# A change to a kernel

A Trainium2 kernel in Tile. Each change is traced through the code before it is run; then its result is given, and at the end why.

## The inputs

From the reference program:

~~~python
D_MODEL = 1024
BATCH = 1
SEQ = 1024
DEPTH = 2
N_MIXERS = 2
HG_HEADS = 8
HG_DK = D_MODEL // HG_HEADS
HG_DV = D_MODEL // HG_HEADS
HG_KDIM = HG_HEADS * HG_DK
HG_VDIM = HG_HEADS * HG_DV
HG_CHUNK = 64
N_HGRN = (DEPTH + 1) // 2
LRU_WIDTH = D_MODEL
LRU_BLOCKS = 4
LRU_BW = LRU_WIDTH // LRU_BLOCKS
CONV_WIDTH = 4
LRU_C = 8.0
N_LRU = DEPTH // 2
D_FF = ((8 * D_MODEL // 3 + 255) // 256) * 256
EPS = 1e-6
kernel_name = "hgrn2_rglru_interleaved_trunk"
_drawn_inputs = setup_inputs
def setup_inputs(seed: int = 0) -> dict:
    key = jax.random.key(seed)
    ks = jax.random.split(key, 24)
    f32 = jnp.float32
    D = D_MODEL
    def nrm(k, shape, fan_in):
        return jax.random.normal(k, shape, f32) * (fan_in ** -0.5)
    x = jax.random.normal(ks[0], (BATCH, SEQ, D), f32)
    norm_mix = 1.0 + 0.02 * jax.random.normal(ks[1], (DEPTH, D), f32)
    norm_ffn = 1.0 + 0.02 * jax.random.normal(ks[2], (DEPTH, D), f32)
    norm_final = 1.0 + 0.02 * jax.random.normal(ks[3], (D,), f32)
    hgrn_w_in = nrm(ks[4], (N_HGRN, D, 2 * HG_KDIM + 2 * HG_VDIM), D)
    hgrn_lb = 0.1 * jax.random.normal(ks[5], (N_HGRN + 1, HG_KDIM), f32)
    hgrn_norm = 1.0 + 0.02 * jax.random.normal(ks[6], (N_HGRN, HG_DV), f32)
    hgrn_w_out = nrm(ks[7], (N_HGRN, HG_VDIM, D), HG_VDIM)
    lru_w_in = nrm(ks[8], (N_LRU, D, 2 * LRU_WIDTH), D)
    lru_conv_w = nrm(ks[9], (N_LRU, CONV_WIDTH, LRU_WIDTH), CONV_WIDTH)
    lru_conv_b = 0.01 * jax.random.normal(ks[10], (N_LRU, LRU_WIDTH), f32)
    lru_wa = nrm(ks[11], (N_LRU, LRU_BLOCKS, LRU_BW, LRU_BW), LRU_BW)
    lru_ba = 0.01 * jax.random.normal(ks[12], (N_LRU, LRU_WIDTH), f32)
    lru_wx = nrm(ks[13], (N_LRU, LRU_BLOCKS, LRU_BW, LRU_BW), LRU_BW)
    lru_bx = 0.01 * jax.random.normal(ks[14], (N_LRU, LRU_WIDTH), f32)
    a0 = jax.random.uniform(ks[15], (N_LRU, LRU_WIDTH), f32, 0.9, 0.999)
    s = a0 ** (1.0 / LRU_C)
    lru_lambda = jnp.log(s) - jnp.log1p(-s)
    lru_w_out = nrm(ks[16], (N_LRU, LRU_WIDTH, D), LRU_WIDTH)
    ffn_w_in = nrm(ks[17], (DEPTH, D, 2 * D_FF), D)
    ffn_w_out = nrm(ks[18], (DEPTH, D_FF, D), D_FF)
    return {"x": x, "norm_mix": norm_mix, "norm_ffn": norm_ffn, "norm_final": norm_final,
            "hgrn_w_in": hgrn_w_in, "hgrn_lb": hgrn_lb, "hgrn_norm": hgrn_norm, "hgrn_w_out": hgrn_w_out,
            "lru_w_in": lru_w_in, "lru_conv_w": lru_conv_w, "lru_conv_b": lru_conv_b,
            "lru_wa": lru_wa, "lru_ba": lru_ba, "lru_wx": lru_wx, "lru_bx": lru_bx,
            "lru_lambda": lru_lambda, "lru_w_out": lru_w_out,
            "ffn_w_in": ffn_w_in, "ffn_w_out": ffn_w_out}
def setup_inputs(seed=0):
    import zlib
    import numpy as np
    out = dict(_drawn_inputs(seed))
    spreads = {}
    factors = {'norm_ffn': 2.933,
     'norm_final': 27.164,
     'hgrn_lb': 6.736,
     'hgrn_norm': 4.136,
     'lru_ba': 200.0,
     'lru_bx': 64.0,
     'lru_conv_b': 8.0,
     'lru_wa': 3.044}
    for name, (base, spread) in spreads.items():
        noise = np.random.default_rng([zlib.crc32(name.encode()), seed]).standard_normal(out[name].shape)
        drawn = base * np.exp(spread * noise) if base else spread * noise
        out[name] = __import__('jax').numpy.asarray(drawn.astype(out[name].dtype))
    for name, factor in factors.items():
        out[name] = (out[name] * factor).astype(out[name].dtype)
    return out
~~~

## The kernel

This version passes the check below.

~~~python
from contextlib import ExitStack
import concourse.bass as bass
import concourse.tile as tile
from concourse import mybir
from concourse.masks import make_identity
from concourse._compat import with_exitstack
F32 = mybir.dt.float32
F32R = mybir.dt.float32r
I32 = mybir.dt.int32
U8 = mybir.dt.uint8
AF = mybir.ActivationFunctionType
ALU = mybir.AluOpType
P = 128
H = 512
EPS = 1e-6
GELU_C = 0.7978845608028654
N_ST, N_BC, N_OUT = 7000.0, 3000.0, 1500.0
G_LV, G_PK, G_PU, G_PO, LAG = 1300.0, 1000.0, 1500.0, 5500.0, 1000.0
@with_exitstack
def tile_trunk(
    ctx: ExitStack,
    tc: tile.TileContext,
    x: bass.AP,
    norm_mix: bass.AP,
    norm_ffn: bass.AP,
    norm_final: bass.AP,
    hgrn_w_in: bass.AP,
    hgrn_lb: bass.AP,
    hgrn_norm: bass.AP,
    hgrn_w_out: bass.AP,
    lru_w_in: bass.AP,
    lru_conv_w: bass.AP,
    lru_conv_b: bass.AP,
    lru_wa: bass.AP,
    lru_ba: bass.AP,
    lru_wx: bass.AP,
    lru_bx: bass.AP,
    lru_lambda: bass.AP,
    lru_w_out: bass.AP,
    ffn_w_in: bass.AP,
    ffn_w_out: bass.AP,
    out: bass.AP,
    stop: int = 99,
):
    nc = tc.nc
    _, S, D = x.shape
    KT = D // P
    NHALF = S // H
    CPH = H // P
    DFF = ffn_w_out.shape[1]
    NH = hgrn_w_in.shape[2] // (4 * P)
    NB = lru_wa.shape[1]
    cp = ctx.enter_context(tc.tile_pool(name="const", bufs=1))
    sp = ctx.enter_context(tc.tile_pool(name="work", bufs=2))
    ps = ctx.enter_context(tc.tile_pool(name="psum", bufs=8, space=bass.MemoryType.PSUM))
    dp = ctx.enter_context(tc.tile_pool(name="spill", bufs=1, space=bass.MemoryType.DRAM))
    keep = tc.keep_in_program_order
    fix = [True]
    def ordered(f):
        def g(*args, **kwargs):
            ins = f(*args, **kwargs)
            return keep(ins) if fix[0] else ins
        return g
    tt = ordered(nc.vector.tensor_tensor)
    ts = ordered(nc.vector.tensor_scalar)
    stt = ordered(nc.vector.scalar_tensor_tensor)
    vcopy = ordered(nc.vector.tensor_copy)
    act = ordered(nc.scalar.activation)
    dma = ordered(nc.sync.dma_start)
    mm = nc.tensor.matmul
    BUFS = {"slab": 57, "raw": 3, "whi": 6, "wlo": 6, "F": 1}
    def t2k(tag, name, dtype=F32):
        return sp.tile([P, H], dtype, tag=tag, name=name, bufs=BUFS.get(tag, 2))
    def slab(name, dtype=F32):
        return t2k("slab", name, dtype)
    def psb(name):
        return ps.tile([P, H], F32, tag="p", name=name, bufs=8)
    def pe(ins):
        return keep(ins)
    ident = cp.tile([P, P], F32, name="ident")
    make_identity(nc, ident[:])
    ones = cp.tile([P, P], F32, name="ones")
    nc.vector.memset(ones[:], 1.0)
    identi = cp.tile([P, P], U8, name="identi")
    nc.vector.tensor_copy(identi[:], ident[:])
    masks = {}
    for m in (1, 2, 4, 8, 16, 32):
        mf = t2k("D", f"mf{m}")[:, :P]
        nc.gpsimd.memset(mf, 0.0)
        v = mf.rearrange("p (b h m) -> p b h m", h=2, m=m)[:, :, 1, :]
        nc.gpsimd.memset(v, 1.0)
        nb = P // (2 * m)
        nc.gpsimd.affine_select(
            out=v, in_=v, pattern=[[-2 * m, nb], [0, m]], compare_op=ALU.is_ge, fill=0.0, base=0, channel_multiplier=1
        )
        nc.gpsimd.affine_select(
            out=v, in_=v, pattern=[[2 * m, nb], [0, m]], compare_op=ALU.is_ge, fill=0.0, base=m - 1, channel_multiplier=-1
        )
        mi = cp.tile([P, P], U8, name=f"mask{m}")
        nc.gpsimd.tensor_copy(mi[:], mf)
        masks[m] = mi
    xT = [cp.tile([P, S], F32, name=f"xT{d}") for d in range(KT)]
    def half_of(d, half):
        return xT[d][:, half * H : (half + 1) * H]
    ss0 = [cp.tile([P, CPH, 2], F32, name=f"ss0_{half}") for half in range(NHALF)]
    xr = {}
    def load_x(half):
        for j in range(D // H):
            for i in range(CPH):
                t0 = half * H + i * P
                xr[half, i, j] = slab(f"xr{half}_{i}_{j}")
                dma(xr[half, i, j][:], x[0, t0 : t0 + P, j * H : (j + 1) * H])
    def turn_x(half, ds, copy):
        for d in ds:
            pt = psb(f"ptx{half}_{d}")
            dj = (d * P) % H
            for i in range(CPH):
                pe(nc.tensor.transpose(pt[:, i * P : (i + 1) * P], xr[half, i, d * P // H][:, dj : dj + P], ident[:]))
            copy(half_of(d, half), pt[:])
    def square_x(half, i, j):
        junk = t2k("A", f"junk{half}_{i}_{j}")
        act(junk[:], xr[half, i, j][:], AF.Square, accum_out=ss0[half][:, i, j : j + 1])
    def factors_x(half):
        st = sp.tile([P, CPH], F32, tag="st0", name=f"st0_{half}")
        tt(st[:], ss0[half][:, :, 0], ss0[half][:, :, 1], ALU.add)
        return rsqrt(f"n0{half}", st[:], 1.0 / D, CPH)
    def split(name, src, tag="slab", lo_engine=None):
        hi = t2k({"slab": "slab", "w": "whi"}[tag], f"hi_{name}", F32R)
        lo = t2k({"slab": "slab", "w": "wlo"}[tag], f"lo_{name}", F32R)
        act(hi[:], src, AF.Copy)
        (lo_engine.tensor_tensor if lo_engine else tt)(lo[:], src, hi[:], ALU.subtract)
        return hi, lo
    def load(name, src, shape):
        raw = sp.tile(shape, F32, tag="raw", name=f"raw_{name}", bufs=BUFS["raw"])
        dma(raw[:], src)
        return raw
    def w_cols(name, w, c0, tag="w"):
        raw = load(name, w[:, c0 : c0 + P].rearrange("(k p) f -> p k f", p=P), [P, KT, P])
        res = []
        for j in range(KT // 4):
            hi, lo = split(f"{name}_{j}", raw[:, 4 * j : 4 * j + 4, :].rearrange("p k f -> p (k f)"), tag)
            res += [(hi[:, k * P : (k + 1) * P], lo[:, k * P : (k + 1) * P]) for k in range(4)]
        return res
    def w_row(name, w, r):
        raw = load(name, w[r : r + P, :], [P, D])
        res = []
        for j in range(D // H):
            hi, lo = split(f"{name}_{j}", raw[:, j * H : (j + 1) * H], "w")
            res += [(hi[:, k * P : (k + 1) * P], lo[:, k * P : (k + 1) * P]) for k in range(4)]
        return res
    clock = [0.0]
    jobs, cores = [], []
    def step(c):
        try:
            c[1] = clock[0] + next(c[0])
        except StopIteration:
            (cores if c in cores else jobs).remove(c)
    def tick(ns):
        clock[0] += ns
        for c in jobs[:]:
            if c[1] <= clock[0]:
                step(c)
        for c in cores[:2]:
            if c[1] <= clock[0] and (c is cores[0] or cores[0][2]["tail"]):
                step(c)
    def start(gen):
        c = [gen, clock[0]]
        jobs.append(c)
        return c
    def finish(c):
        while c in jobs:
            step(c)
    def gemm(pt, ops, first=True, last=True, skip=False, ns=648):
        n = len(ops)
        for i, ((wh, wl), (xh, xl)) in enumerate(ops):
            st = (first and i == 0, last and i == n - 1)
            pe(mm(pt, wh, xh, start=st[0], stop=False, skip_group_check=skip))
            pe(mm(pt, wh, xl, start=False, stop=False, skip_group_check=skip))
            pe(mm(pt, wl, xh, start=False, stop=st[1], skip_group_check=skip))
            tick(ns)
    def rsqrt(name, src, scale, n):
        m = sp.tile([P, n], F32, tag="rs_m", name=f"rm_{name}")
        ts(m[:], src, scale, EPS, ALU.mult, ALU.add)
        yi = sp.tile([P, n], I32, tag="rs_i", name=f"ri_{name}")
        ts(yi[:], m[:].bitcast(I32), -0.5, 1597463007.0, ALU.mult, ALU.add)
        y = yi[:].bitcast(F32)
        for it in range(3):
            a = sp.tile([P, n], F32, tag="rs_a", name=f"ra_{name}_{it}")
            yn = sp.tile([P, n], F32, tag="rs_y", name=f"ry_{name}_{it}")
            tt(a[:], y, y, ALU.mult)
            stt(a[:], a[:], -0.5, m[:], ALU.mult, ALU.mult)
            stt(yn[:], a[:], 1.5, y, ALU.add, ALU.mult)
            y = yn[:]
        return y
    def norm_stats(name, half):
        acc = t2k("u", f"acc_{name}")
        act(acc[:], half_of(0, half), AF.Square)
        for d in range(1, KT):
            sq = t2k("A", f"sq_{name}_{d}")
            act(sq[:], half_of(d, half), AF.Square)
            tt(acc[:], acc[:], sq[:], ALU.add)
        yield N_ST
        st = psb(f"st_{name}")
        for i in range(CPH):
            pe(mm(st[:, i : i + 1], acc[:, i * P : (i + 1) * P], ones[:, 0:1], start=True, stop=True))
        return rsqrt(name, st[:, :CPH], 1.0 / D, CPH)
    def row_scale(name, rs):
        dg = sp.tile([P, CPH, P], F32, tag="slab", name=f"dg_{name}", bufs=BUFS["slab"])
        tt(
            dg[:],
            ident[:].unsqueeze(1).to_broadcast([P, CPH, P]),
            rs.unsqueeze(2).to_broadcast([P, CPH, P]),
            ALU.mult,
        )
        yield N_BC
        bc = psb(f"bc_{name}")
        for i in range(CPH):
            pe(mm(bc[:, i * P : (i + 1) * P], ones[:], dg[:, i, :], start=True, stop=True))
        return bc
    hn = {}
    def norm_half(name, wname, wi, half, rs=None):
        nm = f"{name}{half}"
        if rs is None:
            rs = yield from norm_stats(nm, half)
        bc = yield from row_scale(nm, rs)
        hn[half] = []
        for d in range(KT):
            h = slab(f"hf_{nm}_{d}")
            stt(h[:], half_of(d, half), pc(wname, wi * KT + d), bc[:], ALU.mult, ALU.mult)
            hi, lo = split(f"hn_{nm}_{d}", h[:], lo_engine=nc.gpsimd if d % 2 else None)
            hn[half].append((hi[:], lo[:]))
            yield 0.0
    sops = {}
    def norm_strassen(name, wname, wi, half):
        nm = f"{name}{half}"
        rs = yield from norm_stats(nm, half)
        bc = yield from row_scale(nm, rs)
        K2 = KT // 2
        def normed(d):
            h = slab(f"hs_{nm}_{d}")
            stt(h[:], half_of(d, half), pc(wname, wi * KT + d), bc[:], ALU.mult, ALU.mult)
            return h
        if half == 0:
            sops["f"] = []
            for d in range(KT):
                h = normed(d)
                sops["f"].append(h)
                key = "11" if d < K2 else "21"
                sops.setdefault(key, []).append(split(f"b_{nm}_{d}", h[:], lo_engine=nc.gpsimd if d % 2 else None))
            return
        b11, b21 = sops["f"][:K2], sops["f"][K2:]
        b12, b22, t3 = [], [], []
        sops["t2"] = []
        for j in range(K2):
            b12.append(normed(j))
            b22.append(normed(K2 + j))
            t = slab(f"t3_{nm}_{j}")
            tt(t[:], b22[j][:], b12[j][:], ALU.subtract)
            t3.append(t)
            t = slab(f"t2_{nm}_{j}")
            tt(t[:], t3[j][:], b11[j][:], ALU.add)
            sops["t2"].append(split(f"t2_{nm}_{j}", t[:], lo_engine=nc.gpsimd))
            tt(b11[j][:], b12[j][:], b11[j][:], ALU.subtract)
            tt(b21[j][:], t[:], b21[j][:], ALU.subtract)
        for k, v in (("t1", b11), ("t3", t3), ("t4", b21), ("22", b22)):
            sops[k] = [
                split(f"{k}_{nm}_{j}", v[j][:], lo_engine=nc.gpsimd if j % 3 == 1 else None) for j in range(K2)
            ]
    def hn_ops(ws, half):
        return list(zip(ws, hn[half]))
    def add_x(d, half, po):
        xs = half_of(d, half)
        tt(xs, xs, po[:], ALU.add)
    def lower_bounds():
        lbm, lb0, lb1, omlb = small("lbm"), small("lb0"), small("lb1"), small("omlb")
        tt(lbm[:], pcs("lb", 0, KT), pcs("lb", KT, KT), ALU.max)
        tt(lb0[:], pcs("lb", 0, KT), lbm[:], ALU.subtract)
        tt(lb1[:], pcs("lb", KT, KT), lbm[:], ALU.subtract)
        act(lb0[:], lb0[:], AF.Exp)
        act(lb1[:], lb1[:], AF.Exp)
        tt(lb0[:], lb0[:], lb1[:], ALU.add)
        nc.vector.reciprocal(lb0[:], lb0[:])
        tt(omlb[:], lb1[:], lb0[:], ALU.mult)
        return omlb
    def hgrn(norms, after):
        w_in, w_out = hgrn_w_in[0], hgrn_w_out[0]
        KD = NH * P
        omlb = lower_bounds()
        ats = [sp.tile([P, CPH, P], F32, tag="slab", name=f"at{i}", bufs=BUFS["slab"]) for i in range(2)]
        for a in ats:
            nc.gpsimd.memset(a[:], 0.0)
        n_at = [0]
        state = {}
        def core(h, half, hd, qt, ft, kt, gt, vt, sink, flags):
            nm = f"{h}_{half}"
            ct = lambda a, c: a[:, c * P : (c + 1) * P]
            at = ats[n_at[0] % 2]
            n_at[0] += 1
            lv = psb(f"lv0_{nm}")
            for c in range(CPH):
                pe(mm(ct(lv, c), ct(kt, c), ct(qt, c), start=True, stop=True))
            nc.vector.copy_predicated(
                at[:], identi[:].unsqueeze(1).to_broadcast([P, CPH, P]), lv[:].rearrange("p (c t) -> p c t", t=P)
            )
            qp = t2k("D", f"qp_{nm}")
            tt(qp[:], qt[:], ft[:], ALU.mult)
            yield G_LV
            Tt = t2k("F", f"T_{nm}")
            T, off, m = ft[:], 0, 1
            while m < P:
                lv = psb(f"lv{m}_{nm}")
                if m < 64:
                    for c in range(CPH):
                        pe(mm(ct(lv, c), ct(kt, c), ct(qp, c), start=True, stop=True))
                    sel = lambda a: a.rearrange("p c (b h m) -> p c b h m", h=2, m=m)[:, :, :, 1, :]
                    msk = masks[m][:].rearrange("p (b h m) -> p b h m", h=2, m=m)[:, :, 1, :]
                    msk = msk.unsqueeze(1).to_broadcast([P, CPH, P // (2 * m), m])
                else:
                    for c in range(CPH):
                        pe(
                            mm(
                                lv[0:64, c * 64 : (c + 1) * 64],
                                kt[:, c * P : c * P + 64],
                                qp[:, c * P + 64 : (c + 1) * P],
                                start=True,
                                stop=True,
                            )
                        )
                n2 = H // (2 * m)
                Tv = T.rearrange("p (n h) -> p n h", h=2)
                qv = qp[:].rearrange("p (n h m) -> p n h m", h=2, m=m)[:, :, 1, :]
                kv = kt[:].rearrange("p (n h m) -> p n h m", h=2, m=m)[:, :, 0, :]
                tt(kv, kv, Tv[:, :, 1:2].to_broadcast([P, n2, m]), ALU.mult)
                tt(qv, qv, Tv[:, :, 0:1].to_broadcast([P, n2, m]), ALU.mult)
                Tn = Tt[:, off : off + n2]
                off += n2
                tt(Tn, Tv[:, :, 0], Tv[:, :, 1], ALU.mult)
                if m < 64:
                    nc.vector.copy_predicated(sel(at[:]), msk, sel(lv[:].rearrange("p (c t) -> p c t", t=P)))
                else:
                    nc.scalar.copy(at[0:64, :, 64:P], lv[0:64, : CPH * 64].rearrange("p (c t) -> p c t", t=64))
                T, m = Tn, 2 * m
                yield G_LV
            pk = psb(f"pk_{nm}")
            for c in range(CPH):
                pe(nc.tensor.transpose(ct(pk, c), ct(kt, c), ident[:]))
            kT = slab(f"kT_{nm}")
            act(kT[:], pk[:], AF.Copy)
            yield G_PK
            pu = psb(f"pu_{nm}")
            vs = lambda c: vt[c // 2][:, (c % 2) * 2 * P + hd * P : (c % 2) * 2 * P + (hd + 1) * P]
            Ss = [state.get(h)]
            St = slab(f"S_{nm}")
            for c in range(CPH):
                pe(mm(ct(pu, c), ct(kT, c), vs(c), start=True, stop=True))
            for c in range(CPH):
                if half == NHALF - 1 and c == CPH - 1:
                    continue
                S1 = ct(St, c)
                if Ss[-1] is None:
                    nc.vector.tensor_copy(S1, ct(pu, c))
                else:
                    stt(S1, Ss[-1], T[:, c : c + 1], ct(pu, c), ALU.mult, ALU.add)
                Ss.append(S1)
            state[h] = Ss[-1]
            yield G_PU
            po = psb(f"po_{nm}")
            for c in range(CPH):
                pe(mm(ct(po, c), at[:, c, :], vs(c), start=True, stop=Ss[c] is None))
                if Ss[c] is not None:
                    pe(mm(ct(po, c), ct(qp, c), Ss[c], start=False, stop=True))
            sq = t2k("A", f"osq_{nm}")
            act(sq[:], po[:], AF.Square)
            ss = sp.tile([P, CPH], F32, tag="ss", name=f"ss_{nm}")
            nc.vector.tensor_reduce(
                ss[:], sq[:].rearrange("p (c v) -> p c v", v=P), mybir.AxisListType.X, ALU.add
            )
            rs = rsqrt(f"o{nm}", ss[:], 1.0 / P, CPH)
            on = slab(f"on_{nm}")
            tt(
                on[:].rearrange("p (c v) -> p c v", v=P),
                po[:].rearrange("p (c v) -> p c v", v=P),
                rs.unsqueeze(2).to_broadcast([P, CPH, P]),
                ALU.mult,
            )
            flags["tail"] = True
            yield G_PO
            pt = psb(f"pt_{nm}")
            for c in range(CPH):
                pe(nc.tensor.transpose(ct(pt, c), ct(on, c), ident[:]))
            og = t2k("B", f"og_{nm}")
            stt(og[:], pt[:], pc("hn", 0), gt[:], ALU.mult, ALU.mult)
            sink[half] = split(f"o{nm}", og[:])
        def silu_from(o, name, pt):
            sg = t2k("A", f"sg_{name}")
            act(sg[:], pt[:], AF.Sigmoid)
            tt(o[:], sg[:], pt[:], ALU.mult)
            return o
        def drain(n=0):
            while len(cores) > n:
                step(cores[0])
        def drain_tail(n=0):
            for c in cores[: max(len(cores) - n, 0)]:
                while c in cores and not c[2]["tail"]:
                    step(c)
        def value_weights(hp):
            c0 = 2 * KD + hp * 2 * P
            wv = []
            for j in range(2):
                raw = load(
                    f"v{hp}_{j}",
                    w_in[j * H : (j + 1) * H, c0 : c0 + 2 * P].rearrange("(k p) f -> p k f", p=P),
                    [P, KT // 2, 2 * P],
                )
                for i in range(2):
                    src = raw[:, 2 * i : 2 * i + 2, :].rearrange("p k f -> p (k f)")
                    hi, lo = split(f"v{hp}_{j}_{i}", src, "w", None if hp else nc.gpsimd)
                    wv += [(hi[:, k * 2 * P : (k + 1) * 2 * P], lo[:, k * 2 * P : (k + 1) * 2 * P]) for k in range(2)]
            return wv
        def values_start(wv, side):
            pvs = [psb(f"pv_0_0_{c2}") for c2 in range(CPH // 2)]
            for k in range(KT):
                side(k)
                (xh, xl), (wh, wl) = hn[0][k], wv[k]
                for c in range(CPH):
                    t = slice(c * P, (c + 1) * P)
                    o = pvs[c // 2][:, (c % 2) * 2 * P : (c % 2 + 1) * 2 * P]
                    pe(mm(o, xh[:, t], wh, start=k == 0 and c % 2 == 0, stop=False, skip_group_check=True))
                    pe(mm(o, xh[:, t], wl, start=False, stop=False, skip_group_check=True))
                    pe(mm(o, xl[:, t], wh, start=False, stop=k == KT - 1, skip_group_check=True))
            vt = []
            for c2 in range(CPH // 2):
                vt.append(slab(f"vt_0_0_{c2}"))
                act(vt[-1][:], pvs[c2][:], AF.Copy)
            return vt
        def values(hp, half, wv):
            vt = []
            for c2 in range(CPH // 2):
                pv = psb(f"pv_{hp}_{half}_{c2}")
                for cc in range(2):
                    t = slice((2 * c2 + cc) * P, (2 * c2 + cc + 1) * P)
                    ops = [((xh[:, t], xl[:, t]), w) for (xh, xl), w in zip(hn[half], wv)]
                    gemm(pv[:, cc * 2 * P : (cc + 1) * 2 * P], ops, ns=327)
                if c2 == 0 and hp:
                    drain_tail(1 - half)
                vt.append(slab(f"vt_{hp}_{half}_{c2}"))
                act(vt[-1][:], pv[:], AF.Copy)
            return vt
        def unit(h, half, hd, ws, vt, sink):
            wf, wq, wg = ws
            nm = f"{h}_{half}"
            pf = psb(f"pf_{nm}")
            gemm(pf[:], hn_ops(wf, half))
            drain_tail(1)
            kt = slab(f"k_{nm}")
            ft = t2k("E", f"f_{nm}")
            act(kt[:], pf[:], AF.Sigmoid, scale=-1.0)
            ts(kt[:], kt[:], omlb[:, h : h + 1], None, ALU.mult)
            ts(ft[:], kt[:], -1.0, 1.0, ALU.mult, ALU.add)
            pq = psb(f"pq_{nm}")
            gemm(pq[:], hn_ops(wq, half))
            qt = silu_from(t2k("B", f"q_{nm}"), f"q{nm}", pq)
            pg = psb(f"pg_{nm}")
            gemm(pg[:], hn_ops(wg, half))
            drain(1)
            gt = silu_from(slab(f"g_{nm}"), f"g{nm}", pg)
            flags = {"tail": False}
            cores.append([core(h, half, hd, qt, ft, kt, gt, vt, sink, flags), clock[0] + LAG, flags])
        def out_head(h, sink, ws, halves=range(NHALF)):
            for d in range(KT):
                for hf in halves:
                    while cores and hf not in sink:
                        step(cores[0])
                    po = psb(f"ho_{h}_{d}_{hf}")
                    gemm(po[:], [(ws[d], (sink[hf][0][:], sink[hf][1][:]))])
                    add_x(d, hf, po)
        def out_w(h):
            return w_row(f"ho{h}", w_out, h * P)
        todo = []
        for h in range(NH):
            hp, hd = h // 2, h % 2
            sink = {}
            if hd == 0:
                wv = value_weights(hp)
                if h == 0:
                    vts = [values_start(wv, norms[0])]
                    n1 = norms[1]()
                else:
                    vts = [values(hp, half, wv) for half in range(NHALF)]
            ws = [
                w_cols(f"{n}{h}", w_in, c0 + h * P, "slab" if h == 0 and c0 != KD else "w")
                for n, c0 in (("f", KD), ("q", 0), ("g", 3 * KD))
            ]
            fix[0] = False
            unit(h, 0, hd, ws, vts[0], sink)
            if h == 0:
                finish(n1)
                vts.append(values(hp, 1, wv))
            unit(h, 1, hd, ws, vts[1], sink)
            todo.append((h, sink))
            if 1 <= h < NH - 2:
                out_head(*todo[0], out_w(todo[0][0]))
                todo.pop(0)
        a, b, c = todo
        out_head(*a, out_w(a[0]))
        wb, wc = out_w(b[0]), out_w(c[0])
        out_head(*b, wb, [0])
        out_head(*c, wc, [0])
        n0 = start(after(0))
        out_head(*b, wb, [1])
        out_head(*c, wc, [1])
        drain()
        return [n0, start(after(1))]
    def decay_rates():
        sw, sden, ssq, sser = small("sw"), small("sden"), small("ssq"), small("sser")
        nhz, ncz = small("nhz"), small("ncz")
        lam = pcs("lam", 0, KT)
        keep(act(sw[:], lam, AF.Abs))
        act(sw[:], sw[:], AF.Exp, scale=-1.0)
        keep(ts(sden[:], sw[:], 2.0, None, ALU.add))
        nc.vector.reciprocal(sden[:], sden[:])
        tt(sw[:], sw[:], sden[:], ALU.mult)
        tt(ssq[:], sw[:], sw[:], ALU.mult)
        ts(sser[:], ssq[:], 1.0 / 17, 1.0 / 15, ALU.mult, ALU.add)
        for n in (13, 11, 9, 7, 5, 3, 1):
            tt(sser[:], sser[:], ssq[:], ALU.mult)
            ts(sser[:], sser[:], 1.0 / n, None, ALU.add)
        tt(sser[:], sser[:], sw[:], ALU.mult)
        ts(sw[:], lam, -1.0, 0.0, ALU.mult, ALU.max)
        stt(sw[:], sser[:], 2.0, sw[:], ALU.mult, ALU.add)
        ts(nhz[:], sw[:], 4.0, None, ALU.mult)
        ts(ncz[:], sw[:], -8.0, None, ALU.mult)
        return nhz, ncz
    def lru(norms, after):
        w_in, w_out = lru_w_in[0], lru_w_out[0]
        TB = lru_wa.shape[2] // P
        W = NB * TB * P
        tails, carry = {}, {}
        nhz, ncz = decay_rates()
        def conv_half(n, half, ws):
            res = []
            for i in range(TB):
                c = n * TB + i
                nm = f"{c}_{half}"
                pu = psb(f"pu_{nm}")
                gemm(pu[:], hn_ops(ws[i], half))
                uc = slab(f"uc_{nm}")
                ts(uc[:], pu[:], pc("cw", 3 * KT + c), pc("cb", c), ALU.mult, ALU.add)
                for s in (1, 2, 3):
                    w = pc("cw", (3 - s) * KT + c)
                    stt(uc[:, s:H], pu[:, 0 : H - s], w, uc[:, s:H], ALU.mult, ALU.add)
                    if half:
                        stt(uc[:, 0:s], tails[c][:, 3 - s : 3], w, uc[:, 0:s], ALU.mult, ALU.add)
                if half + 1 < NHALF:
                    tails[c] = sp.tile([P, 3], F32, tag="tail", name=f"tail_{nm}")
                    nc.vector.tensor_copy(tails[c][:], pu[:, H - 3 : H])
                res.append((uc, split(f"uc{nm}", uc[:])))
            return res
        def conv_w(n):
            return [w_cols(f"u{n * TB + i}", w_in, W + (n * TB + i) * P) for i in range(TB)]
        def gelu_w(c):
            return w_cols(f"y{c}", w_in, c * P)
        def gelu2(c, half, wy):
            nm = f"{c}_{half}"
            py = psb(f"py_{nm}")
            gemm(py[:], hn_ops(wy, half))
            y2 = slab(f"y2_{nm}")
            act(y2[:], py[:], AF.Square)
            ts(y2[:], y2[:], 0.044715, 1.0, ALU.mult, ALU.add)
            tt(y2[:], y2[:], py[:], ALU.mult)
            keep(act(y2[:], y2[:], AF.Tanh, scale=GELU_C))
            stt(y2[:], y2[:], 1.0, py[:], ALU.add, ALU.mult)
            return y2
        def recur(n, ucs, y2s):
            wab = []
            for gname, w in (("a", lru_wa[0]), ("x", lru_wx[0])):
                raw = load(f"{gname}{n}", w[n].rearrange("(k p) f -> p k f", p=P), [P, TB, TB * P])
                wab.append(split(f"{gname}{n}", raw[:].rearrange("p k f -> p (k f)"), "w"))
            res = {}
            for half in range(NHALF):
                gates, ths = [], []
                for i in range(TB):
                    c = n * TB + i
                    nm = f"{c}_{half}"
                    for gi, bname in enumerate(("ba", "bx")):
                        pg = psb(f"pg{gi}_{nm}")
                        wh, wl = wab[gi]
                        cols = [slice((k * TB + i) * P, (k * TB + i + 1) * P) for k in range(TB)]
                        us = [ucs[half][k][1] for k in range(TB)]
                        gemm(
                            pg[:],
                            [((wh[:, q], wl[:, q]), (u[0][:], u[1][:])) for q, u in zip(cols, us)],
                        )
                        g = t2k("E" if gi else "B", f"gt{gi}_{nm}")
                        keep(act(g[:], pg[:], AF.Sigmoid, bias=pc(bname, c)))
                        gates.append(g)
                for i in range(TB):
                    c = n * TB + i
                    ths.append(t2k("D", f"th_{c}_{half}"))
                    keep(act(ths[i][:], gates[2 * i][:], AF.Tanh, scale=nhz[:, c : c + 1]))
                for i in range(TB):
                    c = n * TB + i
                    r, th = gates[2 * i], ths[i]
                    keep(act(r[:], r[:], AF.Exp, scale=ncz[:, c : c + 1]))
                    stt(th[:], r[:], 1.0, th[:], ALU.add, ALU.mult)
                    ts(r[:], th[:], -1.0, 1.0, ALU.mult, ALU.add)
                    stt(th[:], r[:], 1.0, th[:], ALU.add, ALU.mult)
                for i in range(TB):
                    c = n * TB + i
                    nm = f"{c}_{half}"
                    r, ig, th = gates[2 * i], gates[2 * i + 1], ths[i]
                    uc, y2 = ucs[half][i][0], y2s[i, half]
                    keep(act(th[:], th[:], AF.Sqrt))
                    tt(ig[:], ig[:], uc[:], ALU.mult)
                    tt(th[:], th[:], ig[:], ALU.mult)
                    hs = t2k("A", f"hs_{nm}")
                    nc.vector.tensor_tensor_scan(
                        hs[:], r[:], th[:], carry[c][:] if half else 0.0, ALU.mult, ALU.add
                    )
                    if half + 1 < NHALF:
                        carry[c] = sp.tile([P, 1], F32, tag="carry", name=f"carry_{nm}")
                        nc.vector.tensor_copy(carry[c][:], hs[:, H - 1 : H])
                    stt(y2[:], hs[:], 0.5, y2[:], ALU.mult, ALU.mult)
                    res[i, half] = split(f"my{nm}", y2[:])
            return res
        def project(n, my, ws, halves=range(NHALF)):
            for d in range(KT):
                for hf in halves:
                    po = psb(f"po_l{n}_{d}_{hf}")
                    ms = [my[i, hf] for i in range(TB)]
                    gemm(po[:], [(w[d], (m[0][:], m[1][:])) for w, m in zip(ws, ms)])
                    add_x(d, hf, po)
        def project_w(n):
            return [w_row(f"lo{n}_{i}", w_out, (n * TB + i) * P) for i in range(TB)]
        finish(norms[0])
        prev = None
        for n in range(NB):
            wu = conv_w(n)
            ucs = [conv_half(n, 0, wu)]
            y2s = {}
            c0 = n * TB
            if n == 0:
                wy = gelu_w(c0)
                y2s[0, 0] = gelu2(c0, 0, wy)
                finish(norms[1])
                ucs.append(conv_half(n, 1, wu))
                y2s[0, 1] = gelu2(c0, 1, wy)
            else:
                ucs.append(conv_half(n, 1, wu))
                if n < NB - 1:
                    project(n - 1, prev, project_w(n - 1))
            for i in range(1 if n == 0 else 0, TB):
                wy = gelu_w(c0 + i)
                for half in range(NHALF):
                    y2s[i, half] = gelu2(c0 + i, half, wy)
            my = recur(n, ucs, y2s)
            if n == NB - 1:
                project(n - 1, prev, project_w(n - 1))
            prev = my
        ws = project_w(NB - 1)
        project(NB - 1, prev, ws, [0])
        n0 = start(after(0))
        project(NB - 1, prev, ws, [1])
        return [n0, start(after(1))]
    def ffn(l, norms, after):
        w_in, w_out = ffn_w_in[l], ffn_w_out[l]
        NF = DFF // P
        K2 = KT // 2
        hd = [dp.tile([P, S], F32, name=f"hd{l}_{f}") for f in range(NF)]
        flat = lambda r, j: r[:, K2 * j : K2 * (j + 1), :].rearrange("p k f -> p (k f)")
        add = nc.gpsimd.tensor_tensor
        def product(pt, name, src, op, first=True):
            hi, lo = split(name, src, "w")
            ks = [slice(k * P, (k + 1) * P) for k in range(K2)]
            ops = [((hi[:, k], lo[:, k]), (o[0][:], o[1][:])) for k, o in zip(ks, sops[op])]
            gemm(pt[:], ops, first, True, True)
        def begin(f):
            nm = f"{l}_{f}"
            rg = load(f"fg{nm}", w_in[:, f * P : (f + 1) * P].rearrange("(k p) f -> p k f", p=P), [P, KT, P])
            pa, pb = psb(f"pa_{nm}"), psb(f"pb_{nm}")
            product(pa, f"a11_{nm}", flat(rg, 0), "11")
            product(pb, f"a12_{nm}", flat(rg, 1), "21")
            c11 = t2k("A", f"c11_{nm}")
            act(c11[:], pa[:], AF.Copy)
            tt(c11[:], c11[:], pb[:], ALU.add)
            act(c11[:], c11[:], AF.Silu)
            return rg, pa, c11
        def rest(f, rg, pa, c11):
            nm = f"{l}_{f}"
            ru = load(
                f"fu{nm}", w_in[:, DFF + f * P : DFF + (f + 1) * P].rearrange("(k p) f -> p k f", p=P), [P, KT, P]
            )
            a11, a12, a21, a22 = flat(rg, 0), flat(rg, 1), flat(ru, 0), flat(ru, 1)
            s1, s2, s3 = t2k("D", f"s1_{nm}"), t2k("E", f"s2_{nm}"), t2k("F", f"s3_{nm}")
            add(s1[:], a21, a22, ALU.add)
            add(s2[:], s1[:], a11, ALU.subtract)
            add(s3[:], a11, a21, ALU.subtract)
            pc_, pd = psb(f"pc_{nm}"), psb(f"pd_{nm}")
            product(pa, f"s2_{nm}", s2[:], "t2", False)
            u2 = t2k("B", f"u2_{nm}")
            act(u2[:], pa[:], AF.Copy)
            product(pc_, f"s1_{nm}", s1[:], "t1")
            add(s2[:], a12, s2[:], ALU.subtract)
            product(pa, f"s3_{nm}", s3[:], "t3", False)
            u3 = t2k("u", f"u3_{nm}")
            act(u3[:], pa[:], AF.Copy)
            c22 = t2k("u", f"c22_{nm}")
            tt(c22[:], u3[:], pc_[:], ALU.add)
            product(pd, f"a22_{nm}", a22, "t4")
            tt(u3[:], u3[:], pd[:], ALU.subtract)
            tt(c11[:], c11[:], u3[:], ALU.mult)
            nc.sync.dma_start(hd[f][:, 0:H], c11[:])
            product(pc_, f"s4_{nm}", s2[:], "22", False)
            tt(u2[:], u2[:], pc_[:], ALU.add)
            act(u2[:], u2[:], AF.Silu)
            tt(u2[:], u2[:], c22[:], ALU.mult)
            nc.sync.dma_start(hd[f][:, H:S], u2[:])
        NJ, DG = NF // 2, KT // 2
        sub, plus = ALU.subtract, ALU.add
        ht = {}
        def h_tile(f, half):
            ht[f, half] = slab(f"ht{l}_{f}_{half}")
            keep(nc.sync.dma_start(ht[f, half][:], hd[f][:, half * H : (half + 1) * H]))
            return ht[f, half][:]
        def w_part(name, f, cols=None):
            if cols is None:
                raw = sp.tile([P, D], F32, tag="raw", name=f"raw_{name}", bufs=BUFS["raw"])
            else:
                raw = slab(f"raw_{name}")
            src = w_out[f * P : (f + 1) * P, :]
            keep(nc.sync.dma_start(raw[:], src if cols is None else src[:, cols * H : (cols + 1) * H]))
            return raw
        def pair(name, wsrc, xsrc):
            w = split(f"w{name}", wsrc, "w")
            return w, split(f"x{name}", xsrc)
        def mul(pt, ops, first=False, tiles=range(DG)):
            (wh, wl), (xh, xl) = ops
            for i in tiles:
                q = slice(i * P, (i + 1) * P)
                gemm(pt[i][:], [((wh[:, q], wl[:, q]), (xh[:], xl[:]))], first, True, True)
        def loads(r, j):
            nm = f"{l}_{r}_{j}"
            top, bot = 2 * j, 2 * j + 1
            if r == 0:
                return w_part(f"a11{nm}", top, 0), h_tile(top, 1), w_part(f"a12{nm}", bot, 0), h_tile(bot, 1)
            if r == 1:
                return w_part(f"at{nm}", top), w_part(f"a22{nm}", bot, 1), h_tile(top, 0), h_tile(bot, 0)
            if r == 2:
                return w_part(f"at{nm}", top), w_part(f"ab{nm}", bot)
            return (w_part(f"a22{nm}", bot, 1),)
        def items(r, j, ld):
            nm = f"{l}_{r}_{j}"
            top, bot = 2 * j, 2 * j + 1
            if r == 0:
                return pair(f"1{nm}", ld[0][:], ld[1]), pair(f"2{nm}", ld[2][:], ld[3])
            if r == 3:
                return pair(f"4{nm}", ld[0][:], ht[bot, 1][:]), None
            a11, a21 = ld[0][:, :H], ld[0][:, H:]
            s1, s2 = t2k("D", f"ds1{nm}"), t2k("E", f"ds2{nm}")
            if r == 1:
                a22 = ld[1][:]
                b11, b21, b12, b22 = ht[top, 1][:], ht[bot, 1][:], ld[2], ld[3]
                keep(add(s1[:], a21, a22, plus))
                keep(add(s2[:], s1[:], a11, sub))
                t2 = t2k("A", f"dt2{nm}")
                tt(b11, b12, b11, sub)
                tt(t2[:], b22, b11, sub)
                tt(b21, b21, t2[:], sub)
                return pair(f"6{nm}", s2[:], t2[:]), pair(f"5{nm}", s1[:], b11)
            a12, a22 = ld[1][:, :H], ld[1][:, H:]
            b12, b22 = ht[top, 0][:], ht[bot, 0][:]
            keep(add(s1[:], a11, a21, sub))
            keep(add(s2[:], a22, s1[:], sub))
            keep(add(s2[:], a12, s2[:], sub))
            tt(b12, b22, b12, sub)
            return pair(f"7{nm}", s1[:], b12), pair(f"3{nm}", s2[:], b22)
        def close_a(r):
            for i in range(DG):
                d, half = [(i, 1), (i, 0), (DG + i, 0), (DG + i, 1)][r]
                add_x(d, half, pa[i])
        def close_b(r):
            for i in range(DG):
                d, half = [(i, 1), (DG + i, 0), (i, 0)][r]
                add_x(d, half, pb[i])
        seq = [(r, j) for r in range(4) for j in range(NJ)]
        lds, its = {}, {}
        def ahead(n, n_ld):
            for m in range(n_ld + 1):
                if n + m < len(seq) and n + m not in lds:
                    lds[n + m] = loads(*seq[n + m])
            if n < len(seq):
                its[n] = items(*seq[n], lds[n])
        finish(norms[0])
        b0 = begin(0)
        b1 = begin(1)
        finish(norms[1])
        rest(0, *b0)
        rest(1, *b1)
        for f in range(2, NF - 1):
            rest(f, *begin(f))
        b0 = begin(NF - 1)
        for n in range(2):
            lds[n] = loads(*seq[n])
        rest(NF - 1, *b0)
        sops.clear()
        pa, pb = [[psb(f"p{n}_{l}_{i}") for i in range(DG)] for n in "ab"]
        res = []
        late = None
        ahead(0, 1)
        for n, (r, j) in enumerate(seq):
            ahead(n + 1, 1)
            ia, ib = its.pop(n)
            mul(pa, ia, n == 0)
            if late:
                rb, jb, ops = late
                mul(pb, ops, rb < 2 and jb == 0)
                if jb == NJ - 1:
                    close_b(rb)
                    if rb == 2:
                        res.append(start(after(0)))
            late = ib and (r, j, ib)
            if j == NJ - 1:
                close_a(r)
        return res + [start(after(1))]
    def final_half(half):
        stats = norm_stats(f"fin{half}", half)
        d0 = next(stats)
        for d in range(KT):
            ts(half_of(d, half), half_of(d, half), pc("fin", d), None, ALU.mult)
        yield d0
        try:
            next(stats)
        except StopIteration as e:
            rs = e.value
        for i in range(CPH):
            t0 = half * H + i * P
            ot = sp.tile([P, D], F32, tag="raw", name=f"ot{half}_{i}", bufs=BUFS["raw"])
            for g in range(KT // 4):
                pt = psb(f"ptf{half}_{i}_{g}")
                for j in range(4):
                    pe(nc.tensor.transpose(pt[:, j * P : (j + 1) * P], xT[4 * g + j][:, t0 : t0 + P], ident[:]))
                if g % 2:
                    ts(ot[:, g * H : (g + 1) * H], pt[:], rs[:, i : i + 1], None, ALU.mult)
                else:
                    act(ot[:, g * H : (g + 1) * H], pt[:], AF.Copy, scale=rs[:, i : i + 1])
            nc.sync.dma_start(out[0, t0 : t0 + P, :], ot[:])
            yield N_OUT
    def dump():
        for d in range(KT):
            nc.sync.dma_start(out[0, d * P : (d + 1) * P, :], xT[d][:])
    def nothing():
        return
        yield
    phases = [
        (hgrn, lambda hf: norm_strassen("n1", "ffn", 0, hf)),
        (lambda n, ah: ffn(0, n, ah), lambda hf: norm_half("n2", "mix", 1, hf)),
        (lru, lambda hf: norm_strassen("n3", "ffn", 1, hf)),
        (lambda n, ah: ffn(1, n, ah), final_half),
    ]
    load_x(0)
    vecs = [
        ("mix", norm_mix.rearrange("l (k p) -> (l k) p", p=P)),
        ("ffn", norm_ffn.rearrange("l (k p) -> (l k) p", p=P)),
        ("fin", norm_final.rearrange("(k p) -> k p", p=P)),
        ("lb", hgrn_lb.rearrange("l (k p) -> (l k) p", p=P)),
        ("hn", hgrn_norm.rearrange("l (k p) -> (l k) p", p=P)),
        ("cw", lru_conv_w.rearrange("j l (k p) -> (j l k) p", p=P)),
        ("cb", lru_conv_b.rearrange("l (k p) -> (l k) p", p=P)),
        ("ba", lru_ba.rearrange("l (k p) -> (l k) p", p=P)),
        ("bx", lru_bx.rearrange("l (k p) -> (l k) p", p=P)),
        ("lam", lru_lambda.rearrange("l (k p) -> (l k) p", p=P)),
    ]
    rows = t2k("F", "rows")[:, :P]
    nrows = sum(v.shape[0] for _, v in vecs)
    col = {}
    r0 = 0
    for name, v in vecs:
        dma(rows[r0 : r0 + v.shape[0], :], v)
        col[name] = r0
        r0 += v.shape[0]
    for j in range(D // H):
        for i in range(CPH):
            square_x(0, i, j)
    turn_x(0, range(KT // 2), vcopy)
    turn_x(0, range(KT // 2, KT), lambda o, i: act(o, i, AF.Copy))
    rs0 = factors_x(0)
    prm_ps = psb("prm_ps")
    pe(nc.tensor.transpose(prm_ps[:, :nrows], rows[:nrows, :], ident[:nrows, :nrows]))
    prm = cp.tile([P, P], F32, name="prm")
    vcopy(prm[:, :nrows], prm_ps[:, :nrows])
    def pc(name, i):
        return prm[:, col[name] + i : col[name] + i + 1]
    def pcs(name, i, n):
        return prm[:, col[name] + i : col[name] + i + n]
    def small(name, n=KT):
        return cp.tile([P, n], F32, name=name)
    norm0 = norm_half("n0", "mix", 0, 0, rs0)
    next(norm0)
    def first_half(k):
        if k == 0:
            load_x(1)
        next(norm0, None)
        square_x(1, k % CPH, k // CPH)
    def second_half():
        def job():
            for d in range(KT):
                turn_x(1, [d], vcopy if d % 2 else lambda o, i: act(o, i, AF.Copy))
                yield 0.0
            yield from norm_half("n0", "mix", 0, 1, factors_x(1))
        return start(job())
    norms = [first_half, second_half]
    for i, (ph, ah) in enumerate(phases):
        if i == stop:
            dump()
            return
        norms = ph(norms, ah if i + 1 != stop else (lambda hf: nothing()))
    for n in norms:
        finish(n)
_INS = [
    "x", "norm_mix", "norm_ffn", "norm_final", "hgrn_w_in", "hgrn_lb", "hgrn_norm", "hgrn_w_out",
    "lru_w_in", "lru_conv_w", "lru_conv_b", "lru_wa", "lru_ba", "lru_wx", "lru_bx", "lru_lambda",
    "lru_w_out", "ffn_w_in", "ffn_w_out",
]
_OUTS = [((1, 1024, 1024), "float32")]
def kernel(**inputs):
    import numpy as _np
    import concourse.bacc as _bacc
    import concourse.tile as _tile
    from concourse import mybir as _mybir
    from concourse.bass_utils import run_bass_kernel_spmd as _run
    nc = _bacc.Bacc("TRN2", target_bir_lowering=False, num_devices=1)
    arrays, args = {}, []
    for name in _INS:
        a = _np.ascontiguousarray(inputs[name])
        arrays[f"in_{name}_dram"] = a
        args.append(nc.dram_tensor(f"in_{name}_dram", a.shape, _mybir.dt.from_np(a.dtype), kind="ExternalInput").ap())
    for i, (shape, dtype) in enumerate(_OUTS):
        dt = _mybir.dt.from_np(_np.dtype(dtype))
        args.append(nc.dram_tensor(f"out_{i}_dram", shape, dt, kind="ExternalOutput").ap())
    with _tile.TileContext(nc) as tc:
        tile_trunk(tc, *args)
    r = _run(nc, [arrays], core_ids=[0])
    return r.results[0]["out_0_dram"]
~~~

## The check

Each version is built for the chip and then run in the instruction-level simulator with its race detector on. The run must end, and the outputs must be finite and agree with the reference within bounds. A version can fail by a data race, a semaphore race, a deadlock, NaN or inf, wrong values, a read of memory that it has not written, or a refusal by the build. The simulator fills memory that was never written with NaN and refuses most reads of bytes that still belong to an earlier tile. Tile gives a tile its slot at its first write; tiles of one tag take their slots in the order in which the code first writes them, while other ready work may be reordered; a deadlock over slots is found when the kernel is built.

## Change 1, to the kernel above

~~~diff
--- before.py
+++ after.py
@@ -14,7 +14,7 @@
 H = 512
 EPS = 1e-6
 GELU_C = 0.7978845608028654
-N_ST, N_BC, N_OUT = 7000.0, 3000.0, 1500.0
+N_SQ, N_BC, N_OUT = 1400.0, 3000.0, 1500.0
 G_LV, G_PK, G_PU, G_PO, LAG = 1300.0, 1000.0, 1500.0, 5500.0, 1000.0
 @with_exitstack
 def tile_trunk(
@@ -68,7 +68,7 @@
     act = ordered(nc.scalar.activation)
     dma = ordered(nc.sync.dma_start)
     mm = nc.tensor.matmul
-    BUFS = {"slab": 57, "raw": 3, "whi": 6, "wlo": 6, "F": 1}
+    BUFS = {"slab": 56, "raw": 3, "whi": 6, "wlo": 6, "F": 1, "sq": 1}
     def t2k(tag, name, dtype=F32):
         return sp.tile([P, H], dtype, tag=tag, name=name, bufs=BUFS.get(tag, 2))
     def slab(name, dtype=F32):
@@ -134,18 +134,18 @@
         raw = sp.tile(shape, F32, tag="raw", name=f"raw_{name}", bufs=BUFS["raw"])
         dma(raw[:], src)
         return raw
-    def w_cols(name, w, c0, tag="w"):
+    def w_cols(name, w, c0, tag="w", lo_engine=None):
         raw = load(name, w[:, c0 : c0 + P].rearrange("(k p) f -> p k f", p=P), [P, KT, P])
         res = []
         for j in range(KT // 4):
-            hi, lo = split(f"{name}_{j}", raw[:, 4 * j : 4 * j + 4, :].rearrange("p k f -> p (k f)"), tag)
+            hi, lo = split(f"{name}_{j}", raw[:, 4 * j : 4 * j + 4, :].rearrange("p k f -> p (k f)"), tag, lo_engine)
             res += [(hi[:, k * P : (k + 1) * P], lo[:, k * P : (k + 1) * P]) for k in range(4)]
         return res
-    def w_row(name, w, r):
+    def w_row(name, w, r, lo_engine=None, tag="w"):
         raw = load(name, w[r : r + P, :], [P, D])
         res = []
         for j in range(D // H):
-            hi, lo = split(f"{name}_{j}", raw[:, j * H : (j + 1) * H], "w")
+            hi, lo = split(f"{name}_{j}", raw[:, j * H : (j + 1) * H], tag, lo_engine)
             res += [(hi[:, k * P : (k + 1) * P], lo[:, k * P : (k + 1) * P]) for k in range(4)]
         return res
     clock = [0.0]
@@ -193,16 +193,23 @@
             y = yn[:]
         return y
     def norm_stats(name, half):
-        acc = t2k("u", f"acc_{name}")
-        act(acc[:], half_of(0, half), AF.Square)
-        for d in range(1, KT):
-            sq = t2k("A", f"sq_{name}_{d}")
+        st = psb(f"st_{name}")
+        for d in range(KT):
+            sq = t2k("sq", f"sq_{name}_{d}")
             act(sq[:], half_of(d, half), AF.Square)
-            tt(acc[:], acc[:], sq[:], ALU.add)
-        yield N_ST
-        st = psb(f"st_{name}")
-        for i in range(CPH):
-            pe(mm(st[:, i : i + 1], acc[:, i * P : (i + 1) * P], ones[:, 0:1], start=True, stop=True))
+            yield N_SQ
+            for i in range(CPH):
+                first = d == 0 and i == 0
+                pe(
+                    mm(
+                        st[:, i : i + 1],
+                        sq[:, i * P : (i + 1) * P],
+                        ones[:, 0:1],
+                        start=first,
+                        stop=d == KT - 1,
+                        skip_group_check=True,
+                    )
+                )
         return rsqrt(name, st[:, :CPH], 1.0 / D, CPH)
     def row_scale(name, rs):
         dg = sp.tile([P, CPH, P], F32, tag="slab", name=f"dg_{name}", bufs=BUFS["slab"])
@@ -557,9 +564,9 @@
                 res.append((uc, split(f"uc{nm}", uc[:])))
             return res
         def conv_w(n):
-            return [w_cols(f"u{n * TB + i}", w_in, W + (n * TB + i) * P) for i in range(TB)]
+            return [w_cols(f"u{n * TB + i}", w_in, W + (n * TB + i) * P, "w", nc.gpsimd) for i in range(TB)]
         def gelu_w(c):
-            return w_cols(f"y{c}", w_in, c * P)
+            return w_cols(f"y{c}", w_in, c * P, "w", nc.gpsimd)
         def gelu2(c, half, wy):
             nm = f"{c}_{half}"
             py = psb(f"py_{nm}")
@@ -575,7 +582,7 @@
             wab = []
             for gname, w in (("a", lru_wa[0]), ("x", lru_wx[0])):
                 raw = load(f"{gname}{n}", w[n].rearrange("(k p) f -> p k f", p=P), [P, TB, TB * P])
-                wab.append(split(f"{gname}{n}", raw[:].rearrange("p k f -> p (k f)"), "w"))
+                wab.append(split(f"{gname}{n}", raw[:].rearrange("p k f -> p (k f)"), "w", nc.gpsimd))
             res = {}
             for half in range(NHALF):
                 gates, ths = [], []
@@ -627,11 +634,11 @@
             for d in range(KT):
                 for hf in halves:
                     po = psb(f"po_l{n}_{d}_{hf}")
-                    ms = [my[i, hf] for i in range(TB)]
+                    ms = [my[i, hf] for i in range(len(ws))]
                     gemm(po[:], [(w[d], (m[0][:], m[1][:])) for w, m in zip(ws, ms)])
                     add_x(d, hf, po)
-        def project_w(n):
-            return [w_row(f"lo{n}_{i}", w_out, (n * TB + i) * P) for i in range(TB)]
+        def project_w(n, tag="w"):
+            return [w_row(f"lo{n}_{i}", w_out, (n * TB + i) * P, nc.gpsimd, tag) for i in range(TB)]
         finish(norms[0])
         prev = None
         for n in range(NB):
@@ -647,20 +654,27 @@
                 y2s[0, 1] = gelu2(c0, 1, wy)
             else:
                 ucs.append(conv_half(n, 1, wu))
+                wy = gelu_w(c0)
+                for half in range(NHALF):
+                    y2s[0, half] = gelu2(c0, half, wy)
                 if n < NB - 1:
-                    project(n - 1, prev, project_w(n - 1))
-            for i in range(1 if n == 0 else 0, TB):
+                    ws = project_w(n - 1)
+                    project(n - 1, prev, ws, [0])
+                    project(n - 1, prev, ws, [1])
+            for i in range(1, TB):
                 wy = gelu_w(c0 + i)
                 for half in range(NHALF):
                     y2s[i, half] = gelu2(c0 + i, half, wy)
+            if n == NB - 1:
+                wl = project_w(n, "slab")
             my = recur(n, ucs, y2s)
-            if n == NB - 1:
-                project(n - 1, prev, project_w(n - 1))
-            prev = my
-        ws = project_w(NB - 1)
-        project(NB - 1, prev, ws, [0])
+            if n < NB - 1:
+                prev = my
+        ws = project_w(NB - 2)
+        project(NB - 2, prev, ws, [0])
+        project(NB - 1, my, wl, [0])
         n0 = start(after(0))
-        project(NB - 1, prev, ws, [1])
+        project(NB - 1, {**prev, **{(TB + i, hf): m for (i, hf), m in my.items()}}, ws + wl, [1])
         return [n0, start(after(1))]
     def ffn(l, norms, after):
         w_in, w_out = ffn_w_in[l], ffn_w_out[l]
@@ -823,15 +837,9 @@
                 close_a(r)
         return res + [start(after(1))]
     def final_half(half):
-        stats = norm_stats(f"fin{half}", half)
-        d0 = next(stats)
+        rs = yield from norm_stats(f"fin{half}", half)
         for d in range(KT):
             ts(half_of(d, half), half_of(d, half), pc("fin", d), None, ALU.mult)
-        yield d0
-        try:
-            next(stats)
-        except StopIteration as e:
-            rs = e.value
         for i in range(CPH):
             t0 = half * H + i * P
             ot = sp.tile([P, D], F32, tag="raw", name=f"ot{half}_{i}", bufs=BUFS["raw"])
~~~

### Trace

1. The diff, hunk by hunk.
 - Constants: `N_ST` becomes `N_SQ = 1400.0`.
 - `BUFS`: "slab" 57 to 56, new tag "sq" with 1 buffer.
 - `w_cols`, `w_row`: new `lo_engine`, and `tag` for `w_row`.
 - `norm_stats`: tags "u" and "A" leave; one PSUM bank `st`, eight squares through "sq", 32 one-column matmuls.
 - `conv_w`, `gelu_w`, `recur`, `project_w`: low parts on `nc.gpsimd`.
 - `project`: the range becomes `len(ws)`.
 - `lru` loop: order of gelu, projection, `wl` in slabs, merged last projection.
 - `final_half`: statistics run to their end before the `pc("fin", d)` scaling.

2. Names. `N_ST` was used only in `norm_stats`, which now yields `N_SQ`. `final_half` uses `yield from`, so `rs` is the generator's return value. Positional calls: `w_cols(name, w, c0, "w", nc.gpsimd)` fits `tag, lo_engine`; `w_row(name, w, r, nc.gpsimd, tag)` fits `lo_engine, tag`. The older `w_cols(..., "slab" ...)` and `w_row(f"ho{h}", w_out, h * P)` still bind. In `split`, tag "slab" sends both parts to "slab". These names close.

3. Space. A [128, 512] fp32 tile takes 2048 bytes per partition. One slab leaves and one "sq" slot arrives, so the sum is unchanged: 57 x 2048 = 56 x 2048 + 2048.

4. PSUM accumulation in `st`. At d=0, i=0 `start=True` clears the has_written bits of the whole 2 KiB bank over all four quadrants, as the Trainium skill's PSUM page says. Column 0 is overwritten. For d=0, i=1..3 the flag is off and the bits are clear, so columns 1 to 3 are overwritten. From d=1 to d=7 every column finds its bit set and accumulates. `pe` keeps the program order on PE, so the first matmul is first. Could another group clear these bits? `st` owns a bank for its lifetime (one [P, 512] fp32 tile fills a bank), so other `start=True` matmuls fall elsewhere. Output per column: M=128 tokens, N=1, K=128 features; the sum of squares per token is right. `rsqrt` then reads one PSUM operand through `ts`.

5. Does the bank held longer block? `psb` has 8 banks; `st` is first written at d=0 and held until `rsqrt` reads it, across seven more yields. Who needs eight banks meanwhile? In the ffn tail, `pa` and `pb` hold 4 + 4 = 8 banks. Norm jobs start there: `start(after(0))` after `close_b(2)`, when `pb` has been closed for the last time. `close_b(2)` occurs when rb=2 and jb=NJ-1, which is executed at n of r=3, j=0. From then `pb`'s four banks are released after their last read, so `st` and `bc` find slots. `start(after(1))` is created after the last `close_a(3)`.

6. The two norm jobs of the next phase. With halves 0 and 1, `finish(norms[0])` runs job 0 to its end. `step` is called by `tick` only for listed jobs, and job 1 is started after the loop, so ticks in later gemms advance it. In `ffn` entering with norms [n0, n1] from `hgrn`: `n0` starts before `out_head(*b, wb, [1])`, advances by ticks, then `drain()`, then job 1 starts, and `finish(norms[0])`. Each `st` is one bank among many short-lived ones; live in `begin`: `pa`, `pb` twice make 4, plus `st`, plus `bc` = 6. `b0`'s `pa` stays, `pb` dies on the add. No eight-bank need appears.

7. The "sq" single slot with interleaved jobs. Writes: the Square at d, then a yield, then four matmuls read it. If two jobs overlap, job A writes sq_d and yields; job B writes its sq into the same slot before A's matmuls are emitted. Then B's first write must wait for A's release, which depends on A's matmuls, emitted later on PE. Is that a cycle? A's matmuls follow on PE in the kept order; B's matmuls need B's Square, which needs A's matmuls. If B's matmuls are emitted before A's, PE waits on itself for ever. So can both be in `norm_stats` at once? In `tick`, all due jobs step. In `lru`, job 0 starts, then `project(NB - 1, ..., [1])` ticks: KT=8 passes of 4 ops x 648 ns = 20.7 us. The stats need 8 x 1400 = 11.2 us, so job 0 leaves the statistics before job 1 starts. In `hgrn`, two out_heads of 8 x 648 = 5.2 us each give 10.4 us, plus `drain()`, whose `step(cores[0])` does not advance the clock.

8. Hence the `hgrn` handover, counted by hand. At `start` c[1] = clock. Ticks come each 648 ns, 16 of them: the first step happens at tick 1 (square 0 and yield; next due clock+1400). Due at 1400 after tick 1 means tick 4 (3 x 648 = 1944). So steps fall at ticks 1, 4, 7, 10, 13, 16: squares 0 to 5 are written, square 5 yielded and unread. Then `start(after(1))` creates job 1, but with no step. In `ffn`, `finish(norms[0])` loops `step(c)` on job 0 alone, with no ticks inside: it drains squares 5 to 7 and the rest. Job 1 takes its first step at the first gemm of `begin(0)`, after job 0 has ended. No overlap.

9. The ffn-to-next handover: job 0 starts at the r=3, j=0 trip; the rest of r=3 has NJ-1 = 10 trips (D_FF = 2816, NF = 22, NJ = 11) of at least 4 ticks, over 25 us, and again `finish(norms[0])` runs first in `lru`. In the last phase the closing `for n in norms: finish(n)` is sequential, with no ticks. In `hgrn`'s own norm, `rs` is passed for half 0, and half 1 uses `factors_x(1)`: `norm_stats` is skipped.

10. Between A's yield and its matmuls, other work does not use tag "sq", so the slot waits only on its own four matmuls, already earlier in PE order than the next square's readers. No `start`/read cycle appears within one job.

11. GpSimd work. `lo_engine.tensor_tensor(lo, src, hi, subtract)` reads `raw` and `hi` in SBUF and writes F32R in SBUF; no PSUM operand. These are not `keep`-ordered, but the "wlo" first write could then run apart from the order of other engines; the same tag is written in code order, and the waits are data waits. Within `recur`, `raw` is an SBUF load, also legal.

12. Slabs in `lru` at `wl`. Held at n=3: hn 2 x 8 x 2 = 32 (`h` temporaries dead). `ucs`: 2 halves x 2 x (uc, hi, lo) = 12, sum 44. `y2s`: 4, sum 48. `prev` (`my` of n=2): 4 pairs = 8, sum 56. Then `wl` asks 2 x 2 x 2 = 8 more, which would be 64 against 56. Does anything free first? `hn` is last read by the last gelu gemm (i=1) at n=3, emitted before `wl`. So 32 slabs become free as those PE reads end, and `wl` follows in order: 24 + 8 = 32.

13. Before that, the peak at n=3: 44 + `prev` 8 + y2 4 = 56, exactly the 56 slots. Trip n=1 or 2: `prev` is 8, y2s[0] makes 2, `uc` 12, `hn` 32: 54 before `project(n-1)` frees 8. At n=3 the `prev` is not freed, and y2s[1] brings 56. The y2 writes of the last fill slot 56; they need no further slab to finish. `uc`'s split adds no hidden slab. At n=0 half 1's `norm_half` holds `dg` and `h` briefly: hn0 16, uc 6, y2 1, fine.

14. `my` in `recur` at n=3: `uc` 12 + y2 4 + `prev` 8 + `wl` 8 + my 8 = 40. Then `start(after(0))` adds `dg` and normed 8 + 8 = 16 pairs plus `f`: norm_strassen half 0 keeps 8 + 16 = 24, plus `dg`. Live then at most: prev 8 + my 8 + wl 8 = 24; 24 + 24 + 1 = 49 of 56.

15. The last projection. `prev` is the result of n=2 since n=3 leaves it. `ws = project_w(2)` takes 4 whi and 4 wlo of 6 and is kept over [0] and [1], with no other "w" split between; norm jobs split into slabs. Keys for [1]: `prev` gives (0,hf),(1,hf), `my` becomes (2,hf),(3,hf), and `ws + wl` has 4 entries, rows 4, 5, 6, 7. For [0] the two calls add in turn. n=0 and n=1 were projected at n=1 and n=2. All blocks are counted once. Repeated names `po_l3_...` differ by half.

16. `wl`'s raw loads: 2 of the 3 "raw" slots, then `recur` needs 2: each waits on splits already emitted. For their data the GpSimd low parts depend only on ACT and DMA. This closes.

17. `final_half`: scaling by norm_final now follows all Squares in code order, so the statistics see unscaled x; the transposes read scaled x.

18. Forecast: a pass. The riskiest access is the single "sq" slot shared by two norm jobs, closed by `finish(norms[0])` running before any tick can step job 1; the 56-slab peak at n=3 fits exactly, with `hn` released before `wl`.

Verdict before the run: it passes the check (chance of passing: 83 in 100).

### Result

The version deadlocked.

~~~text
DeadlockException: Deadlock detected!
Tile raw_fu0_3_6674 (needed by I-6675, InstDMACopy from kernel.py::61) is waiting for a slot of tag 'raw' of pool 'work' (bufs=3); all of that tag's slots are held by raw_fg0_2_6490, raw_fg0_3_6634, raw_fu0_2_6530.
Tile hi_a11_0_2_6494 (needed by I-6496, InstActivation from kernel.py::61) is waiting for a slot of tag 'whi' of pool 'work' (bufs=6); all of that tag's slots are held by hi_a22_0_1_6451, hi_s1_0_1_6414, hi_s2_0_1_6396, hi_s3_0_1_6431, hi_s4_0_0_6366, hi_s4_0_1_6470.
Tile lo_22_n11_3_6279 (needed by I-6281, InstTensorTensor from kernel.py::61) is waiting for a slot of tag 'slab' of pool 'work' (bufs=56); all of that tag's slots are held by hi_22_n11_0_6266, hi_22_n11_1_6270, hi_22_n11_2_6274, hi_22_n11_3_6278, hi_b_n10_0_5961, hi_b_n10_1_5967, hi_b_n10_2_5973, hi_b_n10_3_5979, hi_b_n10_4_5985, hi_b_n10_5_5991, hi_b_n10_6_5997, hi_b_n10_7_6003, hi_t1_n11_0_6218, hi_t1_n11_1_6222, hi_t1_n11_2_6226, hi_t1_n11_3_6230, hi_t2_n11_0_6170, hi_t2_n11_1_6184, hi_t2_n11_2_6198, hi_t2_n11_3_6212, hi_t3_n11_0_6234, hi_t3_n11_1_6238, hi_t3_n11_2_6242, hi_t3_n11_3_6246,  [cut]
If the tiles on a line above must be live at the same time, raise bufs= for their tag or give some of them another tag.
  line 948, in kernel: with _tile.TileContext(nc) as tc:
~~~

## Trying a fix

The slab line shows `lo_22_n11_3` waiting with all 56 slots held; its list is cut. Counted from `norm_strassen`, half 1: the pairs for "11" and "21" hold 16 slabs, t2, t1, t3 and t4 hold 32, and "22" has seven of its eight parts. That is 55. The fp32 source `b22[3]` stays until its low part is written, so the final split needs 57. The cut of "slab" from 57 to 56 set this off. The raw and whi lines are likely its consequences, since `rest` needs the "22" operands. A repair that returns one slab must do so without adding space, because the private "sq" slot took that 2048 bytes. Tag "u" has two slots, and only `rest` uses it otherwise, so the squares fit there.

~~~diff
--- before.py
+++ after.py
@@ -69,5 +69,5 @@
     dma = ordered(nc.sync.dma_start)
     mm = nc.tensor.matmul
-    BUFS = {"slab": 56, "raw": 3, "whi": 6, "wlo": 6, "F": 1, "sq": 1}
+    BUFS = {"slab": 57, "raw": 3, "whi": 6, "wlo": 6, "F": 1}
     def t2k(tag, name, dtype=F32):
         return sp.tile([P, H], dtype, tag=tag, name=name, bufs=BUFS.get(tag, 2))
@@ -196,5 +196,5 @@
         st = psb(f"st_{name}")
         for d in range(KT):
-            sq = t2k("sq", f"sq_{name}_{d}")
+            sq = t2k("u", f"sq_{name}_{d}")
             act(sq[:], half_of(d, half), AF.Square)
             yield N_SQ
~~~

With 57 slabs the last "22" low part gets its slot, and the space total equals that of the passing kernel. Each norm job holds one "u" square across a yield, so two slots cover even two jobs. The tiles `u3` and `c22` are written only after both incoming norms finish and are all emitted before the next job starts. The lru peak of at most 56 slabs fits. What remains open is a fault in the reordered lru or the held statistics bank, which the deadlock hid. Chance of passing: 90 in 100.

The patched version passed the check.

The pass confirms that 57 slabs, with the squares moved to tag "u", remove the deadlock at build time; the patched version was not run on a chip. The patch cures the fault and keeps the change's bank-held statistics, gpsimd low parts and merged projection, giving up only the private "sq" slot. The patch leaves the raw and whi counts at 3 and 6 and passes, which bears out the try's reading of those two waits as consequences. Neither hunk was tested alone.

## Why change 1 failed

The rule comes from the message: a tile waits while every slot of its tag is held. A source tile cannot give up its slot before the instruction that reads it, so the last hi/lo split needs its source and both outputs at once. Each finished pair stays live because `product` reads it again for later values of `f`. Before the change, `"slab": 57` equalled that peak exactly.

On a chip. The build stops while the instructions are being ordered, so no program exists and nothing reaches a chip.

The trace in hindsight. Step 3 is true but stopped short. "One slab leaves and one "sq" slot arrives, so the sum is unchanged" settles the bytes, but not whether 56 slots suffice for the tag. Step 14 then counted "norm_strassen half 0 keeps 8 + 16 = 24" and stopped at half 0. Half 1, which fills the remaining keys, was never counted, and steps 12 and 13 looked for the peak in `lru` instead.

Step 14's "8 + 8 = 16 pairs" is also a slip: half 0 splits 8 pairs, which are 16 tiles, and its total of 24 is right. Step 18 was false in forecasting a pass.

Step 13's 56 at n=3 (32 + 12 + 4 + 8) is only an upper bound, since each write of `y2s[1]` comes after the last gemm that reads `hn` of its half, and it is not the peak of the kernel. The shared "sq" slot of step 7 is not what the message reports, and step 8's order by `finish(norms[0])` stands. The patched version has no "sq" tag.

To carry over. When a change lowers the buffer count of a shared tag, count the tiles live at once in every phase that uses it, including the source of the last split, rather than only the bytes saved.
